# A change to a kernel

A Trainium2 kernel in raw Bass. Each change is traced through the code before it is run; then its result is given, and at the end why.

## The inputs

From the reference program:

~~~python
D_MODEL = 2048
BATCH = 1
SEQ = 256
DEPTH = 1
ATTN_WIDTH = D_MODEL // 2
CONV_WIDTH = D_MODEL - ATTN_WIDTH
D_MIX = ATTN_WIDTH + CONV_WIDTH
DIFF_HEAD_DIM = 64
N_DIFF_HEADS = ATTN_WIDTH // (2 * DIFF_HEAD_DIM)
CONV_KERNEL = 31
Q_BLOCK = 128
PEER_HEADS = 8
PEER_KEYS = 128
N_EXPERTS = PEER_KEYS * PEER_KEYS
PEER_TOPK = 16
PEER_KEY_DIM = 256
PEER_TOK_BLOCK = 64
EPS = 1e-6
IN_COLS = 3 * ATTN_WIDTH + 2 * CONV_WIDTH
kernel_name = "hybrid_diffattn_conformer_peer_block"
_drawn_inputs = setup_inputs
def setup_inputs(seed: int = 0) -> dict:
    key = jax.random.key(seed)
    ks = jax.random.split(key, 24)
    D = D_MODEL
    f32 = jnp.float32
    nrm = lambda k, shape, s: jax.random.normal(k, shape, f32) * s
    gain = lambda k, shape: 1.0 + nrm(k, shape, 0.05)
    return {
        "x": nrm(ks[0], (BATCH, SEQ, D), 1.0),
        "c": nrm(ks[1], (BATCH, D), 1.0),
        "w_ada": nrm(ks[2], (DEPTH, D, 6 * D), 0.2 * D ** -0.5),
        "b_ada": nrm(ks[3], (DEPTH, 6 * D), 0.01),
        "g_pre_mix": gain(ks[4], (DEPTH, D)),
        "g_post_mix": gain(ks[5], (DEPTH, D)),
        "g_pre_ffn": gain(ks[6], (DEPTH, D)),
        "g_post_ffn": gain(ks[7], (DEPTH, D)),
        "w_in": nrm(ks[8], (DEPTH, D, IN_COLS), D ** -0.5),
        "lambda_q1": nrm(ks[9], (DEPTH, DIFF_HEAD_DIM), 0.1),
        "lambda_k1": nrm(ks[10], (DEPTH, DIFF_HEAD_DIM), 0.1),
        "lambda_q2": nrm(ks[11], (DEPTH, DIFF_HEAD_DIM), 0.1),
        "lambda_k2": nrm(ks[12], (DEPTH, DIFF_HEAD_DIM), 0.1),
        "g_subln": gain(ks[13], (DEPTH, 2 * DIFF_HEAD_DIM)),
        "conv_w": nrm(ks[14], (DEPTH, CONV_KERNEL, CONV_WIDTH), CONV_KERNEL ** -0.5),
        "conv_b": nrm(ks[15], (DEPTH, CONV_WIDTH), 0.01),
        "conv_ln_g": gain(ks[16], (DEPTH, CONV_WIDTH)),
        "conv_ln_b": nrm(ks[17], (DEPTH, CONV_WIDTH), 0.01),
        "w_out": nrm(ks[18], (DEPTH, D_MIX, D), D_MIX ** -0.5),
        "peer_wq": nrm(ks[19], (DEPTH, D, PEER_HEADS * PEER_KEY_DIM), D ** -0.5),
        "peer_k1": nrm(ks[20], (DEPTH, PEER_KEYS, PEER_KEY_DIM // 2), (PEER_KEY_DIM // 2) ** -0.5),
        "peer_k2": nrm(ks[21], (DEPTH, PEER_KEYS, PEER_KEY_DIM // 2), (PEER_KEY_DIM // 2) ** -0.5),
        "peer_u": nrm(ks[22], (DEPTH, N_EXPERTS, D), D ** -0.5),
        "peer_v": nrm(ks[23], (DEPTH, N_EXPERTS, D), (PEER_HEADS * PEER_TOPK) ** -0.5),
    }
def setup_inputs(seed=0):
    import zlib
    import numpy as np
    out = dict(_drawn_inputs(seed))
    spreads = {}
    factors = {'g_pre_mix': 3.672,
     'g_post_mix': 4.355,
     'g_post_ffn': 8.0,
     'lambda_q1': 8.0,
     'lambda_k1': 8.0,
     'lambda_k2': 31.777,
     'g_subln': 5.113,
     'conv_b': 8.0,
     'conv_ln_g': 5.733,
     'conv_ln_b': 8.0,
     'lambda_q2': 2.778}
    for name, (base, spread) in spreads.items():
        noise = np.random.default_rng([zlib.crc32(name.encode()), seed]).standard_normal(out[name].shape)
        drawn = base * np.exp(spread * noise) if base else spread * noise
        out[name] = __import__('jax').numpy.asarray(drawn.astype(out[name].dtype))
    for name, factor in factors.items():
        out[name] = (out[name] * factor).astype(out[name].dtype)
    return out
~~~

## The kernel

This version passes the check below. Parts that the changes do not touch are left out, as marked.

~~~python
from contextlib import ExitStack
import math
import concourse.bass as bass
from concourse import mybir
P = 128
D = 2048
T = 256
TD = 192
TS = T - TD
SLICES = P // TS
KC = D // P
HEADS = 8
# ... lines 13 to 16 left out
PEER_HEADS = 8
KEYS = 128
TOPK = 16
# ... lines 20 to 29 left out
PAIRS = HEADS // 2
QK_BLOCKS = 4
SLOTS = 4
EXPERT_BLOCKS = KEYS
def at(i, step, first):
    return first if i is None else i * step + first
class Phase:
    def __init__(self, before, n, per, plain=(), groups=()):
        self.n, self.per, self.plain, self.before, self.groups = n, per, plain, before, groups
# ... lines 39 to 44 left out
        assert self.splits % 2 == 0
    def nth(self, j):
        return self.h + sum(k not in self.plain for k in range(j))
    def count(self, j, i, back=0):
        return at(i, self.splits, self.nth(j) + 1 - back)
PH_WQ = Phase(None, BLOCKS // 4, 8)
PH_UP = Phase(PH_WQ, EXPERT_BLOCKS // 32, 16, groups=tuple(range(22, 30)))
PH_MID = Phase(PH_UP, EXPERT_BLOCKS // 32, 16, plain=(1, 3, 7, 9, 11, 15), groups=(30, 31, 4, 11, 12, 13, 14, 15))
PH_THIRD = Phase(PH_MID, EXPERT_BLOCKS // 32, 16, groups=(5, 6, 7, 8, 9, 10, 16, 17))
PH_LAST = Phase(PH_THIRD, EXPERT_BLOCKS // 32, 16, groups=(0, 1, 2, 3, 18, 19, 20, 21))
PH_DOWN = Phase(PH_LAST, EXPERT_BLOCKS // 8, 16)
U_ORDER = [4 * g + i for ph in (PH_UP, PH_MID, PH_THIRD, PH_LAST) for i in range(4) for g in ph.groups]
assert sorted(U_ORDER) == list(range(EXPERT_BLOCKS))
N_A, N_W = 5 * KC, 2 * KC + 6 * PAIRS
W_QKV, W_OUT = KC, KC + 6 * PAIRS
# ... lines 60 to 69 left out
B_UP = PH_UP.block
B_END = B_UP + EXPERT_BLOCKS
GROUPS = EXPERT_BLOCKS // 4
ROWS = PEER_HEADS * TOPK // SLICES
DOTS_MID_FIRST, DOTS_MID = tuple(range(8, 16)), (1, 2, 5, 6, 9, 10, 13, 14)
DOTS_ROUTE = (0, 1, 3, 4, 5, 6, 8, 9, 11, 12, 13, 14)
N_MID, N_ROUTE = len(DOTS_MID) // 2, len(DOTS_ROUTE) // 2
DOT_ROWS = {PH_MID: 0, PH_THIRD: N_MID * PH_MID.n, PH_LAST: N_MID * PH_MID.n + N_ROUTE * PH_THIRD.n}
# ... lines 78 to 86 stand in the diff
U32 = mybir.dt.uint32
ALU = mybir.AluOpType
ACT = mybir.ActivationFunctionType
AXX = mybir.AxisListType.X
def build_block(nc, x, c, c_row, w_ada, w_gate_f, b_cols, g_cols, rows, w_front, lambdas, g_subln, conv_w,
                conv_vecs, peer_wq, peer_keys, peer_u, u_rows, peer_v, out):
    with ExitStack() as ctx:
# ... lines 94 to 97 left out
        big = sb("big", [P, KEYS * TD + 3 * D])
        routed = big[:, 0:KEYS * TD]
        routed_v = routed.rearrange("p (i t) -> p i t", t=TD)
        routed_by_token = routed.rearrange("p (i t) -> p t i", t=TD)
        def region(start, *shape):
            n = int(math.prod(shape))
            v = big[:, start:start + n]
            if len(shape) == 2:
                v = v.rearrange("p (a b) -> p a b", b=shape[1])
            if len(shape) == 3:
                v = v.rearrange("p (a b c) -> p a b c", b=shape[1], c=shape[2])
            return v
# ... lines 110 to 136 left out
        keysT = region(30080, 2, KEYS)
# ... lines 138 to 140 left out
        s_all = region(12288, 16, 2 * KEYS)
        rt = 0
# ... lines 143 to 147 left out
        st = region(rt, 2, KEYS)
        st2 = region(rt + 256, 2, KEYS)
        cand = region(rt + 512, TOPK, TOPK)
        cand2 = region(rt + 768, TOPK * TOPK)
        picks = region(rt + 1024, 2, TOPK, TOPK)
        v16 = region(rt + 1536, 2, TOPK)
        top16 = region(rt + 1568, TOPK)
        ix16f = region(rt + 1584, 2, TOPK)
        pos_f = region(rt + 1616, 2, TOPK)
        gates = region(rt + 1664, 16, TOPK)
        gate_sum = region(rt + 1920, 16)
        idx = region(rt + 2048, 2, 16, TOPK)
# ... lines 160 to 167 stand in the diff
            pass
        w_low = sb("w_low", [P, RING, UNIT], F32R)
        with nc.sbuf_tensor("early", [P, 5 * D], F32) as early:
            pass
# ... lines 172 to 175 left out
        a_down = a2[:, 0:8 * 2 * TD].rearrange("p (b c) -> p b c", c=2 * TD)
# ... lines 177 to 189 left out
        gsub = sb("gsub", [P, 1])
        x_st = sb("x_st", [P, 2])
        o_st = sb("o_st", [P, 4])
        m_ss, m_st = sb("m_ss", [P, 2, 4]), sb("m_st", [P, 2])
# ... lines 194 to 199 stand in the diff
        token = sb("token", [P, 2])
        row_ix = sb("row_ix", [P, ROWS], U32)
        row_gate, dots, row_act = sb("row_gate", [P, ROWS]), sb("dots", [P, ROWS]), sb("row_act", [P, ROWS])
        dots_now = sb("dots_now", [P, N_ROUTE, 2])
        pair = sel[:, 2 * PUTS:2 * PUTS + TD]
        low = sb("low", [P, TD], F32R)
        ident_r = sb("ident_r", [P, P], F32R)
        tiny = sb("tiny", [P, 32])
        lam_sum, lam_exp, neg_lam = tiny[:, 0:2], tiny[:, 2:4], tiny[:, 4:5]
        mx = [tiny[:, 8:12], tiny[:, 12:16]]
        sums = [tiny[:, 16:20], tiny[:, 20:24]]
        rcp = [tiny[:, 24:28], tiny[:, 28:32]]
# ... lines 212 to 219 stand in the diff
        w_in = [sem(f"w_in{j}") for j in range(SLOTS)]
        mod_used, w_used = sem("mod_used"), sem("w_used")
        c_in, x_in, small_in, bias_in, last_bias_in = (sem("c_in"), sem("x_in"), sem("small_in"), sem("bias_in"),
                                                       sem("last_bias_in"))
# ... lines 224 to 257 left out
        gate_in, gate_exp, sel_ready, sel_step = sem("gate_in"), sem("gate_exp"), sem("sel_ready"), sem("sel_step")
        zeros_made, weights_zero, put_in, weights_put = (sem("zeros_made"), sem("weights_zero"), sem("put_in"),
# ... lines 260 to 263 left out
        expert_made, row_ix_in, row_gate_in = sem("expert_made"), sem("row_ix_in"), sem("row_gate_in")
# ... lines 265 to 284 left out
        def _(sp):
            def bring(ph, i, w, block0=0, after=None):
                for n in range(ph.blocks):
                    block = ph.block + n
                    if block < RING // 2 and i is None:
                        sp.wait_ge(mod_used, N_A - SLOTS + block + 1)
                    else:
                        sp.wait_ge(split_used, at(i, ph.per, 2 * block - RING + 2))
                    src = w[block0 + n] if i is None else \
                        w[bass.ds(i * ph.blocks + block0 + n, 1)].rearrange("o p n -> (o p) n")
                    sp.dma_start(pairs[block % 4], src).then_inc(landed[block % 4], 16)
# ... lines 296 to 298 left out
            sp.dma_start(c_first, c_row.rearrange("(o d) -> o d", o=1)).then_inc(c_in, 16)
            for tt in range(2):
                sp.dma_start(x_tok[:, tt, :], x[tt]).then_inc(x_in, 16)
            def w_load(n):
                if n >= SLOTS:
                    sp.wait_ge(w_used, n - SLOTS + 1)
                sp.dma_start(w_slots[n % SLOTS], w_front[n]).then_inc(w_in[n % SLOTS], 16)
            for n in range(A_GATE):
                if n >= SLOTS:
                    sp.wait_ge(mod_used, n - SLOTS + 1)
# ... lines 309 to 318 stand in the diff
                if j == 1:
                    sp.wait_ge(weights_put, 16 * PUTS)
                    weights_group(0, None)
                    weights_group(1, None)
                if j == 11:
                    sp.wait_ge(at_made, 1)
                    weights_group(2, None)
            def weights_next(j, i):
                if j in (3, 11):
                    g = 1 + j // 8
                    sp.wait_ge(at_made, at(i, 2, g - 1))
                    weights_group(g, i)
            def weights_last(j, i):
                if j == 3:
                    sp.wait_ge(at_made, GROUPS - 2)
                    weights_group(GROUPS - 1, None)
                if j == 7:
                    sp.wait_ge(at_lo, GROUPS // 2)
                    sp.dma_start(x_tok.rearrange("p a b -> p (a b)"), x_saved).then_inc(x2_back, 16)
                    sp.dma_start(gate_f, gate_saved[0, :].partition_broadcast(P)).then_inc(gate_f_back, 16)
            def gate_loads(j, i):
                u = j + PH_WQ.per * (i or 0)
                for g in [g for g in range(KC) if GATE_AT[g] == u]:
                    if g < 2:
                        sp.wait_ge(y_ready, PAIRS)
                    else:
                        sp.wait_ge(ada_used, 2 * (g - 1))
                    sp.dma_start(gate_in_ring[:, g % 2, :], w_gate_f[g]).then_inc(gate_f_in[g % 2], 16)
# ... lines 347 to 350 left out
            for ph, w, block0 in ((PH_UP, peer_u, 0), (PH_MID, peer_u, EXPERT_BLOCKS // 4),
                                  (PH_THIRD, peer_u, EXPERT_BLOCKS // 2), (PH_LAST, peer_u, 3 * EXPERT_BLOCKS // 4)):
                bring(ph, None, w, block0, gate_last if ph is PH_UP else None)
                with sp.Fori(1, ph.n) as i:
                    bring(ph, i, w, block0)
            bring(PH_DOWN, None, peer_v, 0, weights_first)
            with sp.Fori(1, PH_DOWN.n - 1) as i:
                bring(PH_DOWN, i, peer_v, 0, weights_next)
            bring(PH_DOWN, PH_DOWN.n - 1, peer_v, 0, weights_last)
            for n in range(4):
                tt, half = n // 2, slice((n % 2) * UNIT, (n % 2 + 1) * UNIT)
                sp.wait_ge(out_ready, n + 1)
                sp.dma_start(out[tt * P:(tt + 1) * P, half], ff_tok[:, tt, half]).then_inc(out_done, 16)
            sp.wait_ge(out_done, 64)
        @block.gpsimd
        def _(gp):
            gp.memset(ones[:, :], 1.0).then_inc(consts, 1)
            gp.memset(ident[:, :], 0.0).then_inc(pool, 1)
            gp.wait_ge(pool, 1)
            gp.affine_select(out=ident[:, :], in_=ident[:, :], compare_op=ALU.not_equal, fill=1.0, base=0,
                             pattern=[[-1, P]], channel_multiplier=1).then_inc(consts, 1)
            gp.iota(iota[:, :], pattern=[[1, P]], base=0, channel_multiplier=0,
                    allow_small_or_imprecise_dtypes=True).then_inc(consts, 1)
            gp.iota(distm[:, 0:128], pattern=[[-1, 128]], base=0, channel_multiplier=1,
                    allow_small_or_imprecise_dtypes=True).then_inc(pool, 1)
            gp.iota(distm[:, 128:384], pattern=[[-1, 256]], base=128, channel_multiplier=1,
                    allow_small_or_imprecise_dtypes=True).then_inc(pool, 1)
            gp.wait_ge(pool, 3)
            gp.affine_select(out=distm[:, 0:128], in_=distm[:, 0:128], compare_op=ALU.is_ge, fill=FAR, base=0,
                             pattern=[[-1, 128]], channel_multiplier=1).then_inc(consts, 1)
            gp.affine_select(out=distm[:, 128:384], in_=distm[:, 128:384], compare_op=ALU.is_ge, fill=FAR,
                             base=128, pattern=[[-1, 256]], channel_multiplier=1).then_inc(consts, 1)
            gp.memset(upad[:, :, 0:PAD], 0.0).then_inc(consts, 1)
            gp.memset(weights_in[0][:, :, :], 0.0).then_inc(zeros_made, 1)
            for tt in range(2):
                gp.iota(token[:, tt:tt + 1], pattern=[[0, 1]], base=tt * P, channel_multiplier=1,
                        allow_small_or_imprecise_dtypes=True).then_inc(zeros_made, 1)
            gp.memset(acc_gate, 0.0).then_inc(pool, 1)
            gp.wait_ge(pool, 4)
            gp.dma_start(acc_gate[0:1, :], rows[0:1, :]).then_inc(bias_in, 16)
            for n in range(A_GATE, N_A):
                gp.wait_ge(mod_used, max(A_GATE, n - SLOTS + 1))
                gp.dma_start(mod_slots[n % SLOTS], w_ada[n]).then_inc(mod_in[n % SLOTS], 16)
            gp.wait_ge(y_ready, PAIRS)
            gp.memset(acc_last, 0.0).then_inc(pool, 1)
            gp.wait_ge(pool, 5)
            gp.dma_start(acc_last[0:1, :], rows[1:2, :]).then_inc(last_bias_in, 16)
            def gather(n, table, where, done):
# ... lines 399 to 415 stand in the diff
                if n >= 2:
                    gp.wait_ge(row_used, n - 1)
                gather(n, u_rows, got[n % 2], row_in[n % 2])
                for m in range(PUTS_AT[n], PUTS_AT[n + 1]):
                    put_weights(m)
            for n in range(ROWS):
                if n < 2:
                    gp.wait_ge(row_used, ROWS - 1 + n)
                elif n < 4:
                    gp.wait_ge(split_used, PH_DOWN.s)
                    gp.wait_ge(at_made, 1)
                else:
                    gp.wait_ge(v_row_used, n - 3)
                gather(n, v_rows, got[n % 4], v_row_in[n % 4])
        @block.scalar
        def _(act):
# ... lines 432 to 442 left out
            act.activation(tiny[:, 5:6], ones[:, 0:1], ACT.Sqrt).then_inc(x_root, 1)
# ... lines 444 to 469 left out
            def put_qk(p, j):
                e = QK_BLOCKS * p + j
                act.wait_ge(w_used, W_QKV + 6 * p + j + 1)
# ... lines 473 to 475 left out
            def put_v(p):
                act.wait_ge(w_used, W_QKV + 6 * p + 6)
# ... lines 478 to 515 left out
            act.dma_start(g_row, rows[2, :].partition_broadcast(P)).then_inc(g_row_in, 16)
            for p in range(PAIRS):
# ... lines 518 to 532 left out
                else:
                    act.wait_ge(lam_dots, 2)
                    act.activation(lam_exp, lam_sum, ACT.Exp).then_inc(lam_e, 1)
# ... lines 536 to 553 left out
            act.dma_start(g_row, rows[3, :].partition_broadcast(P)).then_inc(g_row_in, 16)
# ... lines 555 to 577 left out
            def hi(ph, j, i):
# ... lines 579 to 581 left out
                if j % 2 == 0:
                    act.wait_ge(landed[s // 2 % 4], at(i, 16 * ph.blocks // 4, 16 * (s // 8 + 1)))
# ... lines 584 to 648 left out
            for j in range(2):
                hi(PH_UP, j, None)
# ... lines 651 to 653 left out
            def whole(b0, i, per):
                act.wait_ge(split_used, at(i, 2 * per, 2 * b0 + 2))
            def put_low(b0, i, per):
                act.wait_ge(split_used, at(i, 2 * per, 2 * b0 + 2))
                act.activation(low[:, :], ps[:, b0 % 2, TD:2 * TD], ACT.Copy).then_inc(low_put, 1)
            def gelu(ph, n, i):
                act.wait_ge(summed, at(i, ph.blocks, ph.block + n - B_UP + 1))
                if n >= 0:
                    place = at(i, 1, 4 * ph.groups[n])
                elif i is None:
                    place = 4 * ph.before.groups[n] + ph.before.n - 1
                else:
# ... lines 666 to 675 stand in the diff
                if j % 2 and not (first and m == 0):
                    put_low(ph.block + m - 1, i, per)
                if first and m < 2:
# ... lines 679 to 690 stand in the diff
                    up_unit(PH_UP, j, None, first=True)
                if j == 3:
                    for n in range(4, 8):
                        copy_scores(n)
                if j == 6:
                    for n in range(2):
                        act.activation(h_twice[:, :, n * TS:(n + 1) * TS], h_full[:, :, TD:T], ACT.Copy)\
# ... lines 698 to 702 left out
                    for g in range(4):
                        act.wait_ge(h_turned, g + 1)
                        act.activation(h_tok[:, g * 512:(g + 1) * 512], ps[:, 4 + g, :], ACT.Copy)\
                            .then_inc(h_tok_made, 1)
# ... lines 707 to 751 stand in the diff
                    up_unit(PH_LAST, j, i)
            def high_group(g, i, made):
                act.wait_ge(at_made, made)
                b = 4 * (g % 2)
                act.activation(a_down[:, b:b + 4, P:P + TD], routed_v[:, bass.ds(at(i, 8, 4 * g), 4), :], ACT.Copy)\
                    .then_inc(at_hi, 1)
            def down(i, last=False):
                for j in range(PH_DOWN.per):
                    if i is not None or j >= 2:
                        hi(PH_DOWN, j, i)
                    if j % 8 == 5 and not (last and j > 8):
                        g = 1 + j // 8
                        high_group(g, i, at(i, 2, g + 1))
# ... lines 765 to 771 left out
            act.wait_ge(dots_put, PH_MID.n + PH_THIRD.n + PH_LAST.n)
# ... lines 773 to 790 left out
            act.activation(tiny[:, 5:6], ones[:, 0:1], ACT.Sqrt).then_inc(x_root, 1)
# ... lines 792 to 804 left out
        def _(pe):
            def add_low(b, i, per):
                pe.wait_ge(low_put, at(i, per, b - B_UP + 1))
                pe.matmul(ps[:, b % 2, 0:TD], ident_r[:, :], low[:, :], start=False, stop=True,
                          skip_group_check=True).then_inc(summed, 1)
            def product(ph, n, i, ahead=None):
                b = ph.block + n
                if i is None and b < B_UP + 2:
                    pe.wait_ge(gemm_evac, 10 + 2 * (b - B_UP))
                else:
                    pe.wait_ge(gemm_evac, at(i, ph.blocks, b - 1))
                for half in range(2):
                    if half and (b > B_UP or i is not None):
# ... lines 818 to 889 left out
            def scores(h):
# ... lines 891 to 893 left out
                place = QK_BLOCKS * (h // 2 % 2) + h % 2
# ... lines 895 to 910 left out
            def values(h):
# ... lines 912 to 918 left out
                first, second = [slice((2 * (h % 2) + qb) * P, (2 * (h % 2) + qb + 1) * P) for qb in range(2)]
# ... lines 920 to 963 left out
            def mix_step(half, j, banks=range(4)):
                n = W_OUT + 8 * half + j
                pe.wait_ge(*w_arrived(n))
                for k in range(2):
                    place = 2 * j + k
                    if 6 <= place < 14:
                        pe.wait_ge(z_ready, place - 5)
# ... lines 971 to 1109 left out
            def down(i):
                for j in range(PH_DOWN.per):
                    blk = j // 2
                    if j % 8 == 0:
                        pe.wait_ge(at_lo, at(i, 2, j // 8 + 1))
                    pe.wait_ge(hi_ready, PH_DOWN.count(j, i))
                    first, low, second = (a_down[:, blk, P:2 * P], a_down[:, blk, 0:P], a_down[:, blk, 2 * P:3 * P])
# ... lines 1117 to 1134 left out
            pe.wait_ge(v_row_used, ROWS)
# ... lines 1136 to 1146 left out
        def _(dve):
            count = [0]
            def link(ins):
                count[0] += 1
                ins.then_inc(vec, 1)
# ... lines 1152 to 1154 left out
            def lo(ph, j, i):
                s, h = ph.s + j, ph.nth(j)
                if j not in ph.plain:
                    dve.wait_ge(hi_ready, ph.count(j, i))
                    dve.tensor_tensor(w_low[:, s % RING, :], raw[:, s % RING, :], w_hi[:, h % 2, :].bitcast(F32),
                                      ALU.subtract).then_inc(lo_ready, 1)
# ... lines 1161 to 1164 left out
            def dots_at(ph, j, i, halves, per, before):
# ... lines 1166 to 1170 left out
                if half == 0:
                    dve.wait_ge(row_in[buf], at(i, 16 * per // 2, 16 * ((first + n) // 2 + 1)))
                if n == 0 and half == 0:
                    if i is not None or before:
                        dve.wait_ge(dots_put, at(i, 1, before))
# ... lines 1176 to 1181 left out
                if j == halves[-1]:
                    many = len(halves) // 2
                    dve.wait_ge(row_used, at(i, per, first + many))
                    dve.tensor_tensor(dots[:, bass.ds(at(i, per, first), many)], dots_now[:, 0:many, 0],
                                      dots_now[:, 0:many, 1], ALU.add).then_inc(dots_put, 1)
            def gate_f_step(n):
# ... lines 1188 to 1193 left out
                dve.scalar_tensor_tensor(acc_last[:, half], gate_in_ring[:, g % 2, half], cT[:, g:g + 1],
                                         acc_last[:, half], ALU.mult, ALU.add).then_inc(ada_used, 1)
# ... lines 1196 to 1213 left out
            dve.tensor_scalar(x_st[:, :], x_st[:, :], 1.0 / D, EPS, ALU.mult, ALU.add).then_inc(x_var, 1)
# ... lines 1215 to 1221 left out
            for k in range(KC):
# ... lines 1223 to 1228 left out
                if k == KC - 1:
                    for n in range(2):
                        link(dve.tensor_tensor(lam_in[:, 2 * n, :], lam_in[:, 2 * n, :], lam_in[:, 2 * n + 1, :],
                                               ALU.mult))
                        dve.tensor_reduce(lam_sum[:, n:n + 1], lam_in[:, 2 * n, :], AXX, ALU.add).then_inc(lam_dots, 1)
# ... lines 1234 to 1237 left out
                dve.tensor_scalar(modc[:, 1, k:k + 1], macc[:, 1, k:k + 1], b_col[:, 1, k:k + 1],
                                  g_col[:, 0, k:k + 1], ALU.add, ALU.mult).then_inc(mod_made, 1)
            def conv_taps(a, b):
                for step in range(a, b):
                    ch, j = 2 * (step // (2 * TAPS)) + step % 2, step % (2 * TAPS) // 2
                    if j == 0:
                        dve.tensor_scalar(convT[:, ch, :], upad[:, ch, 0:T], conv_wt[:, ch, 0:1],
                                          conv_v[:, 0, ch:ch + 1], ALU.mult, ALU.add).then_inc(tap, 1)
                    else:
                        dve.wait_ge(tap, step - 1)
                        dve.scalar_tensor_tensor(convT[:, ch, :], upad[:, ch, j:j + T], conv_wt[:, ch, j:j + 1],
                                                 convT[:, ch, :], ALU.mult, ALU.add).then_inc(tap, 1)
            s_read_m = (s_first, s_read)
            def head_scores(h):
# ... lines 1252 to 1254 left out
                for m in range(2):
                    dve.scalar_tensor_tensor(probs[:, h % 2, m, :], distm, -SLOPES[h] / SCALE,
                                             ps[:, 2 + m, 0:384], ALU.mult, ALU.add).then_inc(s_read_m[m], 1)
# ... lines 1258 to 1276 left out
            def heads_variance(p):
                dve.wait_ge(o_ss, 2 * p + 2)
                dve.tensor_scalar(o_st[:, :], o_st[:, :], 1.0 / P, EPS, ALU.mult, ALU.add).then_inc(o_var, 1)
            def heads_scale(p):
                dve.wait_ge(o_root, p + 1)
                dve.reciprocal(o_st[:, :], o_st[:, :]).then_inc(o_rcp, 1)
            def sum_channels(src):
                dve.tensor_reduce(stat[:, 1, :], src.rearrange("p c t -> p t c"), AXX, ALU.add).then_inc(chan_sum, 1)
# ... lines 1285 to 1329 left out
            dve.tensor_tensor(convT, convT, bcast_t(stat[:, 0, :], 8), ALU.subtract).then_inc(ln_cent, 1)
# ... lines 1331 to 1382 left out
            def variance(st, done):
                dve.tensor_scalar(st, st, 1.0 / D, EPS, ALU.mult, ALU.add).then_inc(done, 1)
            def mix_scale(tt):
                dve.wait_ge(mix_sq, 6 + 2 * tt)
                link(dve.tensor_reduce(m_st[:, tt:tt + 1], m_ss[:, tt, :], AXX, ALU.add))
                variance(m_st[:, tt:tt + 1], m_var)
                dve.wait_ge(m_root, tt + 1)
                link(dve.reciprocal(m_st[:, tt:tt + 1], m_st[:, tt:tt + 1]))
                dve.wait_ge(mix_gated, 6 + 2 * tt)
            def residual(n):
                tt, half = n // 2, slice((n % 2) * UNIT, (n % 2 + 1) * UNIT)
                dve.scalar_tensor_tensor(x_tok[:, tt, half], mg[:, tt, half], m_st[:, tt:tt + 1],
                                         x_tok[:, tt, half], ALU.mult, ALU.add).then_inc(x2_ready, 1)
            def x2_variance(tt):
                dve.wait_ge(x2_sq, 2 * tt + 2)
                link(dve.tensor_tensor(x2_st[:, tt:tt + 1], x2_ss[:, tt, 0:1], x2_ss[:, tt, 1:2], ALU.add))
                variance(x2_st[:, tt:tt + 1], x2_var)
            def x2_diagonal(tt):
                dve.wait_ge(x2_root, tt + 1)
                link(dve.reciprocal(x2_st[:, tt:tt + 1], x2_st[:, tt:tt + 1]))
# ... lines 1403 to 1419 left out
            def low_chunk(k):
                dve.wait_ge(h_put, k + 1)
                dve.wait_ge(h_hi, k + 1)
                dve.tensor_tensor(a_lo[:, k, :], h_full[:, k, :], a_hi[:, k, :].bitcast(F32), ALU.subtract)\
# ... lines 1424 to 1435 left out
            def experts(ph, q, i, base, row0):
                r = at(i, 2, q + row0)
                j0 = q * (ph.per // 2)
                step = [0]
                def chain(ins, before_max=False):
                    step[0] += 1
                    ins.then_inc(vec, 1)
                    dve.wait_ge(vec, at(i, 2 * CHAIN_STEPS, base + q * CHAIN_STEPS + step[0]))
                    if before_max:
                        dve.memset(tiny[:, 7:8], 0.0)
                early = ph is PH_UP and i is None and q == 0
                second = ph is PH_UP and i is None and q == 1
                def lo_first(n):
                    if not early:
# ... lines 1450 to 1455 stand in the diff
                lo_first(0)
                dve.wait_ge(sc_copied, 4 if early else 8)
                chain(dve.tensor_copy(st.rearrange("p a b -> p (a b)"),
                                      s_all[:, bass.ds(r, 1), :].rearrange("p o n -> p (o n)")), True)
# ... lines 1460 to 1463 left out
                if second:
                    gate_row_out()
                for half in range(2):
                    dve.max_index(ix16[:, half, 0:8], v16[:, half, 0:8], st[:, half, :])
# ... lines 1468 to 1475 stand in the diff
                for half in range(2):
                    dve.max_index(ix16[:, half, 8:16], v16[:, half, 8:16], st2[:, half, :])
                lo_first(3)
                chain(dve.tensor_tensor(cand, v16[:, 0, :].unsqueeze(2).to_broadcast([P, TOPK, TOPK]),
                                        v16[:, 1, None, :].to_broadcast([P, TOPK, TOPK]), ALU.add), True)
# ... lines 1481 to 1484 left out
                chain(dve.match_replace(cand2, top16[:, 0:8], flat, LOWEST), True)
                chain(dve.max(top16[:, 8:16], cand2), True)
                lo(ph, j0 + 5, i)
                chain(dve.max_index(pos16[:, 0, 8:16], top16[:, 8:16], cand2))
# ... lines 1489 to 1495 stand in the diff
                chain(dve.tensor_tensor(picks, pos_f.unsqueeze(3).to_broadcast([P, 2, TOPK, TOPK]),
                                        iota[:, None, None, 0:TOPK].to_broadcast([P, 2, TOPK, TOPK]), ALU.is_equal))
                lo(ph, j0 + 7, i)
                chain(dve.tensor_tensor(picks, picks, ix16f[:, :, None, :].to_broadcast([P, 2, TOPK, TOPK]),
                                        ALU.mult))
# ... lines 1501 to 1530 stand in the diff
                for g in range(4):
                    cols = slice(g * 512, (g + 1) * 512)
                    dve.tensor_tensor(gate_row[:, cols], ps[:, 4 + g, :], g_row[:, cols], ALU.mult)\
                        .then_inc(gate_f_made, 1)
# ... lines 1535 to 1538 left out
                with dve.Fori(1, ph.n) as i:
                    for q in range(2):
                        experts(ph, q, i, base, row0)
                count[0] = base + 2 * ph.n * CHAIN_STEPS
                dve.wait_ge(vec, count[0])
# ... lines 1544 to 1558 stand in the diff
                        lo(ph, j, i)
            def make_group(g, i, back):
                dve.wait_ge(weights_back[g % 2], back)
                dst = routed_v[:, bass.ds(at(i, 8, 4 * g), 4), :]
                dve.tensor_tensor(dst, dst, weights_in[g % 2][:, :, :], ALU.mult).then_inc(at_made, 1)
            def low_group(g, i):
                dve.wait_ge(at_hi, at(i, 2, g + 1))
                b = 4 * (g % 2)
                blocks = bass.ds(at(i, 8, 4 * g), 4)
                dve.tensor_tensor(a_down[:, b:b + 4, 0:P], routed_v[:, blocks, 0:P],
                                  a_down[:, b:b + 4, P:2 * P].bitcast(F32), ALU.subtract)
                dve.tensor_tensor(a_down[:, b:b + 4, P + TD:2 * TD], routed_v[:, blocks, P:TD],
                                  a_down[:, b:b + 4, 2 * P:P + TD].bitcast(F32), ALU.subtract).then_inc(at_lo, 1)
            def down(i, last=False):
                for j in range(PH_DOWN.per):
                    g = 1 + j // 8
                    if j % 8 == 5 and not (last and j > 8):
                        make_group(g, i, at(i, 16, 16 * (g // 2 + 1)))
                    if j % 8 == 7 and not (last and j > 8):
                        low_group(g, i)
                    if i is not None or j >= 2:
                        lo(PH_DOWN, j, i)
                    sums_at = SUMS_AT if i is not None else SUMS_FIRST
                    if j in sums_at:
                        add_row(sums_at.index(j), i)
            def add_row(m, i):
                n, half, cols = m // 2, m % 2, slice((m % 2) * UNIT, (m % 2 + 1) * UNIT)
                if half == 0:
                    dve.wait_ge(v_row_in[n], at(i, 16, 16))
                if i is None and n == 0:
                    d = dve.tensor_scalar(acc[:, cols], got[n][:, cols], row_act[:, 0:1], None, ALU.mult)
                else:
                    dve.wait_ge(v_row_used, at(i, 4, n))
                    d = dve.scalar_tensor_tensor(acc[:, cols], got[n][:, cols], row_act[:, bass.ds(at(i, 4, n), 1)],
                                                 acc[:, cols], ALU.mult, ALU.add)
# ... lines 1594 to 1600 left out
            dve.memset(pair[:, 0:TS], 0.0).then_inc(pair_made, 1)
            dve.memset(pair[:, P:TD], 0.0).then_inc(pair_made, 1)
            dve.tensor_tensor(pair[:, TS:P], ident[:, 0:TS], ident[:, TS:P], ALU.add).then_inc(pair_made, 1)
            dve.wait_ge(row_gelu, 1)
            dve.wait_ge(row_gate_in, 16 * SLICES)
            link(dve.tensor_tensor(row_act[:, :], dots[:, :], row_gate[:, :], ALU.mult))
# ... lines 1607 to 1612 left out
            def f_gate(tt, g):
                cols = slice(g * 512, (g + 1) * 512)
# ... lines 1615 to 1623 left out
            def f_variance(tt):
                dve.wait_ge(f_sq, 4 * tt + 4)
                link(dve.tensor_reduce(f_st[:, tt:tt + 1], f_ss[:, tt, :], AXX, ALU.add))
                dve.tensor_scalar(f_st[:, tt:tt + 1], f_st[:, tt:tt + 1], 1.0 / D, EPS, ALU.mult, ALU.add)\
                    .then_inc(f_var, 1)
            def finish_tile(tt):
# ... lines 1630 to 1632 left out
                for n in range(2):
                    half = slice(n * UNIT, (n + 1) * UNIT)
                    dve.scalar_tensor_tensor(ff_tok[:, tt, half], ff_tok[:, tt, half], f_st[:, tt:tt + 1],
                                             x_tok[:, tt, half], ALU.mult, ALU.add).then_inc(out_ready, 1)
# ... lines 1637 to 1645 left out
def kernel(x, c, w_ada, b_ada, g_pre_mix, g_post_mix, g_pre_ffn, g_post_ffn, w_in, lambda_q1, lambda_k1,
# ... lines 1647 to 1662 left out
    heads = blocks(w[:, :D])
# ... lines 1664 to 1701 left out
~~~

## The check

Each version is built for the chip and then run in the instruction-level simulator with its race detector on. The run must end, and the outputs must be finite and agree with the reference within bounds. A version can fail by a data race, a semaphore race, a deadlock, NaN or inf, wrong values, a read of memory that it has not written, or a refusal by the build. The simulator fills memory that was never written with NaN and refuses most reads of bytes that still belong to an earlier tile.

## Change 1, to the kernel above

~~~diff
--- before.py
+++ after.py
@@ -78,9 +78,11 @@
 assert DOT_ROWS[PH_LAST] + N_ROUTE * PH_LAST.n == ROWS and N_MID % 2 == N_ROUTE % 2 == 0
 PUTS_SECOND, PUTS_FIRST = PEER_HEADS * TOPK // 2, PEER_HEADS * TOPK
 PUTS = PUTS_SECOND + PUTS_FIRST
-PUTS_BEHIND = [0, 8] + [4] * (DOT_ROWS[PH_THIRD] - 2) + [0] * 3 + [4, 3, 3, 3] * 12
-PUTS_AT = [min(sum(PUTS_BEHIND[:n]), PUTS) for n in range(ROWS + 1)]
-assert PUTS_AT[DOT_ROWS[PH_THIRD]] == PUTS_SECOND and PUTS_AT[ROWS] == PUTS
+PAIR_HEADS = PEER_HEADS // 2
+PUTS_UP = 3 * PUTS_SECOND // PAIR_HEADS
+PUTS_BEHIND = [0] + [4] * (DOT_ROWS[PH_THIRD] - 1) + [2, 2] + ([2] * 8 + [0]) * 5
+PUTS_AT = [min(PUTS_UP + sum(PUTS_BEHIND[:n]), PUTS) for n in range(ROWS + 1)]
+assert PUTS_AT[ROWS] == PUTS
 SUMS_FIRST, SUMS_AT = (6, 8, 9, 10, 12, 13, 14, 15), (0, 2, 4, 6, 8, 10, 12, 14)
 F32 = mybir.dt.float32
 F32R = mybir.dt.float32r
@@ -160,8 +162,8 @@
         idx1, idx2 = idx[:, 0], idx[:, 1]
         expert_f = region(rt + 2560, PEER_HEADS, TOPK)
         expert_u = region(rt + 2688, P).bitcast(U32)
-        put_second = region(rt + 2816, PEER_HEADS, TOPK).bitcast(U32)
-        put_f = region(rt + 2944, P)
+        put_f = region(rt + 1936, 2, TOPK)
+        picked = region(rt + 2816, 2 * SLICES, PEER_HEADS, TOPK // SLICES)
         ix16 = sb("ix16", [P, 2, TOPK], U32)
         pos16 = sb("pos16", [P, 3, TOPK], U32)
         with nc.sbuf_tensor("raw", [P, RING, UNIT], F32) as raw:
@@ -194,6 +196,7 @@
         x2_ss, x2_st = sb("x2_ss", [P, 2, 2]), sb("x2_st", [P, 2])
         f_ss, f_st = sb("f_ss", [P, 2, 4]), sb("f_st", [P, 2])
         sel = sb("sel", [P, 2 * P + 2 * PUTS_SECOND + TD])
+        put = sel[:, 0:2 * PUTS].rearrange("p (m n) -> p m n", m=2)
         put_gate = sel[:, 0:PUTS]
         put_at = sel[:, PUTS:2 * PUTS].bitcast(U32)
         weights_in = (sb("weights_in0", [P, 4, TD]), sb("weights_in1", [P, 4, TD]))
@@ -212,8 +215,8 @@
         ps = ctx.enter_context(nc.psum_tensor("ps", [P, 8, 512], F32))
         x_saved = nc.dram_tensor("x_saved", (P, 2 * D), F32, kind="Internal").ap()
         gate_saved = nc.dram_tensor("gate_saved", (1, D), F32, kind="Internal").ap()
-        weights = nc.dram_tensor("weights", (GROUPS, P, 4 * TD), F32, kind="Internal").ap()
-        weight_elements = weights.rearrange("g p (n o) -> (g p n) o", o=1)
+        weights = nc.dram_tensor("weights", (P, KEYS * TD), F32, kind="Internal").ap()
+        weight_elements = weights.rearrange("p (n o) -> (p n) o", o=1)
         landed = [sem(f"landed{j}") for j in range(RING // 2)]
         mod_first = [sem(f"mod_first{j}") for j in range(SLOTS)]
         mod_in = [sem(f"mod_in{j}") for j in range(SLOTS)]
@@ -309,10 +312,18 @@
                 sp.dma_start(mod_slots[n % SLOTS], w_ada[n]).then_inc(mod_first[n % SLOTS], 16)
                 if n % 2:
                     w_load(n // 2)
+            def clear_weights(n):
+                if n == 0:
+                    sp.wait_ge(zeros_made, 1)
+                dst = weights[:, n * 8 * TD:(n + 1) * 8 * TD].rearrange("p (a n) -> p a n", a=2)
+                zeros = weights_in[0][:, :, :].rearrange("p a t -> p (a t)")
+                sp.dma_start(dst, zeros[:, None, :].to_broadcast([P, 2, 4 * TD])).then_inc(weights_zero, 16)
             for n in range(KC, N_W):
                 w_load(n)
+                if W_QKV <= n < W_QKV + GROUPS // 2:
+                    clear_weights(n - W_QKV)
             def weights_group(g, i):
-                src = weights[g] if i is None else weights[bass.ds(i * 2 + g, 1)].rearrange("o p n -> (o p) n")
+                src = weights[:, bass.ds(at(i, 8 * TD, 4 * TD * g), 4 * TD)]
                 sp.dma_start(weights_in[g % 2][:, :, :].rearrange("p a t -> p (a t)"), src)\
                     .then_inc(weights_back[g % 2], 16)
             def weights_first(j, i):
@@ -399,17 +410,21 @@
                 gp.indirect_dma_start(where, None, table, bass.IndirectOffsetOnAxis(ap=row_ix[:, n:n + 1], axis=0))\
                     .then_inc(done, 16)
             def put_weights(n):
-                head_first = n % (TOPK // 2) == 0 if n < PUTS_SECOND else n % TOPK == 0
+                second = n < PUTS_SECOND
+                per_head = TOPK // 2 if second else TOPK
                 if n == 0:
                     gp.wait_ge(weights_zero, 16 * GROUPS // 2)
-                    gp.wait_ge(put_in, 16 * 2 * SLICES)
-                elif n == PUTS_SECOND:
-                    gp.wait_ge(sel_ready, 2)
-                if head_first and n:
+                if second and n % (2 * per_head) == 0:
+                    gp.wait_ge(put_in, 16 * SLICES * (n // (2 * per_head) + 1))
+                elif n % (2 * per_head) == 0:
+                    gp.wait_ge(sel_ready, 2 * (PAIR_HEADS + (n - PUTS_SECOND) // (2 * per_head) + 1))
+                if n and n % per_head == 0:
                     gp.wait_ge(weights_put, 16 * n)
                 gp.indirect_dma_start(weight_elements, bass.IndirectOffsetOnAxis(ap=put_at[:, n:n + 1], axis=0),
                                       put_gate[:, n:n + 1], None, compute_op=ALU.add).then_inc(weights_put, 16)
             v_rows = peer_v.rearrange("b p d -> (b p) d")
+            for m in range(PUTS_UP):
+                put_weights(m)
             gp.wait_ge(gate_f_saved, 16)
             gp.wait_ge(row_ix_in, 32)
             for n in range(ROWS):
@@ -666,10 +681,16 @@
                     place = at(i, 1, 4 * ph.groups[n] - 1)
                 act.activation(routed_v[:, bass.ds(place, 1), :].rearrange("p o t -> p (o t)"),
                                ps[:, (ph.block + n) % 2, 0:TD], ACT.Gelu).then_inc(gemm_evac, 1)
-            def clear_weights(q, i):
-                dst = weights[bass.ds(at(i, 8, 2 * q), 2)].rearrange("g p n -> p g n")
-                zeros = weights_in[0][:, :, :].rearrange("p a t -> p (a t)")
-                act.dma_start(dst, zeros[:, None, :].to_broadcast([P, 2, 4 * TD])).then_inc(weights_zero, 16)
+            def pair_exp(b, row, i):
+                act.wait_ge(gate_in, at(i, 2, 2 * b + 2))
+                heads = gates[:, bass.ds(at(i, 2, row), 2), :]
+                act.activation(heads, heads, ACT.Exp).then_inc(gate_exp, 1)
+            def pack_pair(b, n, i):
+                if n == 0:
+                    act.wait_ge(sel_ready, at(i, 2, 2 * b + 2))
+                src = picked[0:TS, 2 * n:2 * n + 2, bass.ds(at(i, 2, 2 * b), 2), :].rearrange("p m h k -> p m (h k)")
+                dst = put[n * TS:(n + 1) * TS, :, bass.ds(at(i, TOPK, TOPK * b), TOPK)]
+                act.dma_start(dst, src).then_inc(put_in, 16)
             def up_unit(ph, j, i, first=False):
                 hi(ph, j, i)
                 m, per = j // 2, ph.blocks
@@ -679,12 +700,7 @@
                     return
                 if j % 2 == 0:
                     gelu(ph, m - 2, i)
-                elif m % 2 and ph is PH_UP:
-                    clear_weights(m // 2, i)
             for j in range(PH_UP.per):
-                if j == 3:
-                    act.wait_ge(zeros_made, 1)
-                    clear_weights(0, None)
                 if j == 10:
                     act.wait_ge(gate_f_sum, 1)
                 if j >= 2:
@@ -707,45 +723,43 @@
             with act.Fori(1, PH_UP.n) as i:
                 for j in range(PH_UP.per):
                     up_unit(PH_UP, j, i)
+                    if j == 1:
+                        pair_exp(-1, -2, i)
+                    if j in (5, 7):
+                        pack_pair(-1, j // 7, i)
             for j in range(PH_MID.per):
                 up_unit(PH_MID, j, None)
                 if j == 1:
-                    act.wait_ge(gate_in, 1)
-                    act.activation(gates[:, 0:PEER_HEADS], gates[:, 0:PEER_HEADS], ACT.Exp).then_inc(gate_exp, 1)
+                    pair_exp(PAIR_HEADS - 1, PEER_HEADS - 2, None)
                 if j == 2:
                     act.wait_ge(expert_made, 1)
                     for n in range(SLICES):
                         act.dma_start(row_ix[n * TS:(n + 1) * TS, :],
                                       expert_u[P - TS:P, n * ROWS:(n + 1) * ROWS]).then_inc(row_ix_in, 16)
                     act.wait_ge(x2_saved, 16)
-                if j == 5:
-                    act.wait_ge(sel_ready, 1)
-                    for n in range(SLICES):
-                        heads = slice(n * ROWS // TOPK, (n + 1) * ROWS // TOPK)
-                        act.dma_start(row_gate[n * TS:(n + 1) * TS, :].rearrange("p (h k) -> p h k", k=TOPK),
-                                      gates[P - TS:P, heads, :]).then_inc(row_gate_in, 16)
-                        picks_now = slice(n * TOPK // 2, (n + 1) * TOPK // 2)
-                        for place, src in ((put_gate, gates[0:TS, 0:PEER_HEADS, picks_now]),
-                                           (put_at, put_second[0:TS, :, picks_now])):
-                            act.dma_start(place[n * TS:(n + 1) * TS, 0:PUTS_SECOND]
-                                          .rearrange("p (h k) -> p h k", k=TOPK // 2), src).then_inc(put_in, 16)
+                if j in (5, 7):
+                    n = j // 7
+                    pack_pair(PAIR_HEADS - 1, n, None)
+                    act.dma_start(row_gate[n * TS:(n + 1) * TS, :],
+                                  picked[P - TS:P, 2 * n, :, :].rearrange("p h k -> p (h k)")).then_inc(row_gate_in, 16)
             with act.Fori(1, PH_MID.n) as i:
                 for j in range(PH_MID.per):
                     up_unit(PH_MID, j, i)
+                    if j == 1:
+                        pair_exp(PAIR_HEADS - 1, PEER_HEADS - 2, i)
             for j in range(PH_THIRD.per):
                 up_unit(PH_THIRD, j, None)
                 if j == 1:
-                    act.wait_ge(gate_in, 2)
-                    act.activation(gates[:, PEER_HEADS:], gates[:, PEER_HEADS:], ACT.Exp).then_inc(gate_exp, 1)
+                    pair_exp(2 * PAIR_HEADS - 1, 2 * PEER_HEADS - 2, None)
             with act.Fori(1, PH_THIRD.n) as i:
                 for j in range(PH_THIRD.per):
                     up_unit(PH_THIRD, j, i)
             for j in range(PH_LAST.per):
                 if j == 2:
-                    act.wait_ge(sel_ready, 2)
+                    act.wait_ge(sel_ready, 2 * 2 * PAIR_HEADS)
                     act.wait_ge(row_ix_in, 16 * SLICES)
                     act.wait_ge(row_gate_in, 16 * SLICES)
-                    act.wait_ge(put_in, 16 * 2 * SLICES)
+                    act.wait_ge(put_in, 16 * SLICES * PAIR_HEADS)
                 up_unit(PH_LAST, j, None)
             with act.Fori(1, PH_LAST.n) as i:
                 for j in range(PH_LAST.per):
@@ -1450,6 +1464,7 @@
                         lo(ph, j0 + n, i)
                 if early:
                     dve.wait_ge(x2_saved, 16)
+                    dve.wait_ge(zeros_made, 3)
                     for n in range(4):
                         lo(PH_UP, n, None)
                         gate_f_step(2 * KC - 4 + n)
@@ -1468,8 +1483,10 @@
                     d = dve.match_replace(st2[:, half, :], v16[:, half, 0:8], st[:, half, :], LOWEST)
                 chain(d, True)
                 lo_first(2)
-                if ph is PH_MID and i is None and q == 0:
-                    tile_gates(0, gates[:, 0:PEER_HEADS], put_second)
+                if q == 0 and ph is PH_UP and i is not None:
+                    pair_gates(-1, 0, i)
+                if q == 0 and ph is PH_MID:
+                    pair_gates(PAIR_HEADS - 1, 0 if i is None else 1, i)
                 for half in range(2):
                     d = dve.max(v16[:, half, 8:16], st2[:, half, :])
                 chain(d, True)
@@ -1489,7 +1506,7 @@
                 dve.tensor_scalar(pos16[:, 1, :], pos16[:, 0, :], 4, None, ALU.logical_shift_right)
                 dve.tensor_copy(ix16f, ix16[:, :, :])
                 dve.tensor_scalar(gates[:, bass.ds(r, 1), :].rearrange("p o n -> p (o n)"), top16, top16[:, 0:1],
-                                  None, ALU.subtract)
+                                  None, ALU.subtract).then_inc(gate_in, 1)
                 chain(dve.tensor_scalar(pos16[:, 2, :], pos16[:, 0, :], 15, None, ALU.bitwise_and))
                 chain(dve.tensor_copy(pos_f, pos16[:, 1:3, :]))
                 lo(ph, j0 + 6, i)
@@ -1501,30 +1518,30 @@
                 chain(dve.tensor_reduce(idx[:, :, bass.ds(r, 1), :].rearrange("p m o n -> p m (o n)"), picks, AXX,
                                         ALU.add))
                 assert step[0] == CHAIN_STEPS
-            sel_steps = [0]
-            def sel_link(ins):
-                sel_steps[0] += 1
-                ins.then_inc(sel_step, 1)
-                dve.wait_ge(sel_step, sel_steps[0])
-            def tile_gates(n, out_gate, out_at):
-                rows = slice(n * PEER_HEADS, (n + 1) * PEER_HEADS)
-                dve.wait_ge(gate_exp, n + 1)
-                sel_link(dve.tensor_reduce(gate_sum[:, rows], gates[:, rows], AXX, ALU.add))
-                sel_link(dve.reciprocal(gate_sum[:, rows], gate_sum[:, rows]))
-                dve.tensor_tensor(out_gate, gates[:, rows], gate_sum[:, rows].unsqueeze(2)
-                                  .to_broadcast([P, PEER_HEADS, TOPK]), ALU.mult)
+            def pair_gates(b, n, i):
+                row = at(i, 2, 2 * b)
+                def sel_link(ins, step):
+                    ins.then_inc(sel_step, 1)
+                    dve.wait_ge(sel_step, at(i, 3, 3 * b + step))
+                heads = bass.ds(row, 2)
                 if n:
-                    dve.wait_ge(put_in, 16 * 2 * SLICES)
+                    places = bass.ds(at(i, 2 * TOPK, PUTS_SECOND + (b - PAIR_HEADS) * 2 * TOPK), 2 * TOPK)
+                    out_gate, out_at = (v[:, places].rearrange("p (h n k) -> p h n k", n=SLICES, k=TOPK // SLICES)
+                                        for v in (put_gate, put_at))
                 else:
-                    dve.wait_ge(zeros_made, 3)
-                sel_link(dve.tensor_copy(put_second, idx1[:, rows]))
-                sel_link(dve.tensor_scalar(put_second, put_second, 3, None, ALU.bitwise_and))
-                dve.tensor_copy(expert_f, put_second)
-                places = put_f.rearrange("p (h k) -> p h k", k=TOPK)
-                sel_link(dve.tensor_scalar(places, idx1[:, rows], float(KEYS * TD), token[:, 1 - n:2 - n], ALU.mult, ALU.add))
-                sel_link(dve.scalar_tensor_tensor(places, idx2[:, rows], float(4 * TD), places, ALU.mult, ALU.add))
-                sel_link(dve.scalar_tensor_tensor(places, expert_f, float(-(KEYS - 1) * TD), places, ALU.mult, ALU.add))
-                dve.tensor_copy(out_at, places).then_inc(sel_ready, 1)
+                    halves = picked.rearrange("p (n m) h k -> p m h n k", m=2)
+                    out_gate, out_at = halves[:, 0, heads], halves[:, 1, heads].bitcast(U32)
+                def by_slice(v):
+                    return v.rearrange("p h (n k) -> p h n k", n=SLICES)
+                dve.wait_ge(gate_exp, at(i, 1, b + 1))
+                sel_link(dve.tensor_reduce(gate_sum[:, 0:2], gates[:, heads, :], AXX, ALU.add), 1)
+                sel_link(dve.reciprocal(gate_sum[:, 0:2], gate_sum[:, 0:2]), 2)
+                dve.tensor_tensor(out_gate, by_slice(gates[:, heads, :]), gate_sum[:, 0:2].unsqueeze(2).unsqueeze(3)
+                                  .to_broadcast([P, 2, SLICES, TOPK // SLICES]), ALU.mult).then_inc(sel_ready, 1)
+                sel_link(dve.scalar_tensor_tensor(put_f, idx2[:, heads, :], float(KEYS), idx1[:, heads, :], ALU.mult,
+                                                  ALU.add), 3)
+                dve.tensor_scalar(out_at, by_slice(put_f), float(TD), token[:, 1 - n:2 - n], ALU.mult, ALU.add)\
+                    .then_inc(sel_ready, 1)
             def gate_row_out():
                 dve.wait_ge(gate_f_sum, 1)
                 dve.wait_ge(g_row_in, 32)
@@ -1544,15 +1561,13 @@
             all_experts(PH_UP, 0)
             link(dve.scalar_tensor_tensor(expert_f, idx1[:, 0:PEER_HEADS, :], float(KEYS), idx2[:, 0:PEER_HEADS, :],
                                           ALU.mult, ALU.add))
-            dve.tensor_copy(expert_u, expert_f.rearrange("p h k -> p (h k)")).then_inc(expert_made, 1)
-            dve.memset(tiny[:, 6:7], 0.0).then_inc(gate_in, 1)
+            dve.tensor_copy(expert_u.rearrange("p (n h k) -> p h n k", n=SLICES, k=TOPK // SLICES),
+                            expert_f.rearrange("p h (n k) -> p h n k", n=SLICES)).then_inc(expert_made, 1)
             all_experts(PH_MID, PEER_HEADS)
-            dve.memset(tiny[:, 6:7], 0.0).then_inc(gate_in, 1)
             for ph in (PH_THIRD, PH_LAST):
                 for j in range(ph.per):
                     if ph is PH_THIRD and j == 3:
-                        tile_gates(1, put_gate[:, PUTS_SECOND:PUTS].rearrange("p (h k) -> p h k", k=TOPK),
-                                   put_at[:, PUTS_SECOND:PUTS].rearrange("p (h k) -> p h k", k=TOPK))
+                        pair_gates(2 * PAIR_HEADS - 1, 1, None)
                     lo(ph, j, None)
                 with dve.Fori(1, ph.n) as i:
                     for j in range(ph.per):
~~~

### Trace

1. The diff in order.
 - Constants: PAIR_HEADS=4, PUTS_UP=48, new PUTS_BEHIND/PUTS_AT.
 - Regions: `put_f` at 1936 (32 columns), `picked` at 2816 (4·8·8); `put` is a view of `sel`.
 - DRAM `weights` becomes (P, KEYS*TD), with matching element and group views.
 - SP: `clear_weights` moves here from ACT.
 - gp: new waits in `put_weights`; 48 puts move ahead of the gathers.
 - ACT: `pair_exp`, `pack_pair`, the row_gate source, changed waits in PH_LAST.
 - DVE: `gate_in` on the gate write, `pair_gates` for `tile_gates`, `expert_u` order, zeros_made wait moved.

2. Put counts. DOT_ROWS[PH_THIRD] = 4·4 = 16, so the list has 1+15+2+45 = 63 entries with sum 60+4+80 = 144. Then 48+144 = 192 = PUTS, and the assertion holds.

3. Regions. gate_sum ends at 1936, put_f covers 1936–1968, idx starts at 2048. picked covers 2816–3072, the place of the old put_second and put_f. 3072/192 = 16 blocks, groups 0–3, which PH_LAST overwrites. `sel` is 256+128+192 = 576 wide; put covers 0–384 and `pair` starts at 384. Index m of `put` is gate at 0 and address at 1, matching put_gate and put_at. No overlap appears in the printed lines.

4. DRAM layout. The address is (idx2·128+idx1)·192+token, so row p = idx2, column idx1·192+token. That is exact below 2^24 (maximum about 3.1M). `weights_group` reads columns 768g, or 1536i+768g in the loop, which are blocks 4g..4g+3 of `routed_v`. Consistent.

5. Clearing. W_QKV = KC = 16, so n = 16..31 clears 16 strips of 1536 columns, 24576 in all. weights_zero reaches 256, and gp waits `16 * GROUPS // 2` = 256, the full count. The source is guarded by `sp.wait_ge(zeros_made, 1)`. Could this block SP for ever? The memset sits behind local gp work only, so no. weights_in[0] is rewritten by weights_group only after weights_put 3072, and the first put followed weights_zero. Ordered.

6. Gate and exp counts. Two `gate_in` increments come per iteration. PH_UP i=1: pair_exp waits 2 and takes rows 0–1; i=3 waits 6, rows 4–5; MID first waits 8, rows 6–7; MID i=1 waits 10, rows 8–9; THIRD waits 16, rows 14–15. pair_gates waits gate_exp 1, 3, 4, 5 and 8 in those places. sel_step waits are 3i−3+step, 9+step, 3i+9+step and 21+step, and three links per pair agree. sel_ready ends at 16, which PH_LAST waits for.

7. Deadlock between ACT and DVE? DVE at q=0 waits for ACT's exp at j=1, after lo 0..2 have been passed; put_low at j=1 waits only for the previous block. ACT's pack at j=5 waits for sel_ready, which follows that exp. No cycle. gp: put 48 follows gather 1 and needs put_in 128, which comes at MID j=7, before dots need row 2. Put 64 follows gather 5 and needs sel_ready 10, given in MID i=1 before row 6 is needed. Put 96 follows gather 13 and needs 12. Closed.

8. DVE operands. put_f and gate_sum have producers followed by sel_link waits. idx rows come from the previous iteration, whose last chain step was waited. token is covered by the zeros_made 3 wait in the early block. Outputs have three free dimensions, as `picks` does. For n=1, places are 32i+32: 64, 96, 128, then 160 in THIRD; none overlaps columns 0–63. Nothing is unwritten.

9. Row order. expert_u is now (n h k), and row_gate takes `picked[P - TS:P, 2 * n, :, :]`, also h k inside slice n. Both pair correctly.

10. Duplicate addresses: within one put, partitions 0–63 and 64–127 hold different picks of one head and token, so addresses differ; heads are separated by `wait_ge(weights_put, 16 * n)`, which is every put issued so far.

11. Packing and put_in. `act.dma_start(dst, src).then_inc(put_in, 16)` runs twice per pair, in UP i=1, 2, 3 and MID first: eight DMAs, 128 in all. gp waits `16 * SLICES * (n // (2 * per_head) + 1)`: 32 at n=0, 64 at 16, 96 at 32, 128 at 48. The old code had four DMAs and one wait for all 64. Is the wait for 32 met only by pair 0's two DMAs? Pair 1's pack in i=2 is issued after `act.wait_ge(sel_ready, 4)`, a DVE fact. The printed ACT lines have no wait on put_in before PH_LAST, and DVE's old wait on put_in is gone. gp's progress after its wait feeds no semaphore that ACT waits for in PH_UP: weights_put is waited by SP in PH_DOWN.

12. So nothing in the printed lines makes pair 0's DMAs land before pair 1's are issued. The Trainium skill's DMA page states that a semaphore counts up to 16 engine completions per DMA, that completion is not FIFO per issuing engine, and that two DMAs in flight on one semaphore can let a wait pass before the earlier one has landed. With 16 from one slice, 8 from the other and 8 from pair 1, put_in reads 32 while part of put[.., 0:16] is missing. The same holds at 64 and 96; only 128 is a full count. The rest of the code uses one semaphore per slot (`landed[block % 4]`, `row_in[n % 2]`, `weights_back[g % 2]`) or a full count. Time spacing of a whole iteration makes it unlikely in a timed run, yet it is no order.

13. Forecast. Counts, addresses, layout and deadlock checks close. The remaining fault is put_in: partial waits of 32, 64 and 96 on a semaphore that later, unordered DMAs also raise. A detector that goes by ordering meets it as a semaphore race, ahead of the resulting unordered read of put_at and put_gate. Line 577–581 and other omitted ACT lines could in principle order it, but no printed line does.

Verdict before the run: it fails with a semaphore race (chance of passing: 22 in 100).

### Result

The version failed with a semaphore race.

~~~text
SemaphoreRace: Activation (I-2899) increments semaphore 210:put_in from 32 to 48 and is not ordered after Pool (I-1016)'s wait for it >= 32, which can be met by Activation (I-2899) (incremented it to 16), Activation (I-2937) (incremented it to 32) and also by Activation (I-2937) (incremented it to 32) and this update: on hardware the wait may pass after either.
~~~

## Trying a fix

Step 12 found it. I-2899 and I-2937 are likely `pack_pair`'s slice-0 and slice-1 DMAs; pair 1's slice-0 DMA takes `put_in` from 32 to 48, unordered with I-1016's wait. ACT must see each pair landed before packing another.

~~~diff
--- before.py
+++ after.py
@@ -728,4 +728,6 @@
                     if j in (5, 7):
                         pack_pair(-1, j // 7, i)
+                    if j == PH_UP.per - 1:
+                        act.wait_ge(put_in, at(i, 16 * SLICES, 0))
             for j in range(PH_MID.per):
                 up_unit(PH_MID, j, None)
~~~

The new waits are 32, 64 and 96 at the ends of the three loop passes, so pairs 1, 2 and 3 raise `put_in` only after the counted DMAs have landed. The last pair keeps the full wait of 128. Those DMAs were issued earlier in the pass and wait for no later engine, so no deadlock arises. The main risk is a second fault behind this one, chiefly in left-out uses of `sel` or the `picked` columns. Chance of passing: 77 in 100.

The patched version passed the check.

The pass confirms that the wait closes the race; the patched version was not run on a chip. It cures the fault. "ACT must see each pair landed before packing another" is too strong: one semaphore per pair would also do. The wait ends each trip, so the next trip's `pair_exp` and first units stand behind the DMAs too; that overlap is given up. By the same rule a wait at the head of the next `pack_pair`, before its first DMA, would order the increments as well and keep it.

## Why change 1 failed

Where a partial wait counts DMA increments, an increment that it does not count is safe only if it is ordered after that wait, or after the increments which the wait counted. The Trainium skill's DMA page gives the ground for DMAs: completion is not FIFO per issuing engine, so the order in which ACT issues them is not enough.

Before the change, the printed waits on `put_in`, on Pool, DVE and ACT, were each for all 64. By that page, Pool's waits for 32, 64 and 96 in change 1 could pass on a chip before the DMAs that they count have landed.

The trace in hindsight. The forecast of the trace was right. Step 11 decided it, with waits of 32, 64, 96 and 128 and no printed ACT wait on `put_in` before PH_LAST; step 12 then applied the page's completion rule. The "one wait for all 64" of step 11 counts Pool's alone, for DVE and ACT waited for 64 as well. Step 10 describes puts 0 to 63 only: from put 64 on, the 128 partitions of one put hold 128 tokens, whose addresses differ by the token. The result settles the doubt of step 13: no left-out ACT line ordered these increments. The patched version keeps the other new counts, addresses and layout, so its pass is consistent with the closings of steps 2 to 10. The unordered read of `put_at` and `put_gate` that step 13 names is a consequence of the same fault, and the added wait removes it too.

To carry over. When a wait on a DMA semaphore counts only some of the DMAs that raise it, check that each DMA it does not count is issued only after the counted ones have fully landed, or after the partial wait itself; an order through other engines' semaphores does not by itself give that, but one that leads through a wait for the counted DMAs does.
